# A change to a kernel

A Trainium2 kernel in raw Bass. Each change is traced through the code before it is run; then its result is given, and at the end why.

## The inputs

From the reference program:

~~~python
D_MODEL = 1024
BATCH = 1
SEQ = 256
DEPTH = 1
DA_HEADS = 8
DA_HEAD_DIM = 64
DA_V_DIM = 2 * DA_HEAD_DIM
DA_QK_W = DA_HEADS * 2 * DA_HEAD_DIM
DA_V_W = DA_HEADS * DA_V_DIM
Q_BLOCK = 128
DIL_PAIRS = ((128, 1), (512, 4), (2048, 16))
DIL_HEADS_PER_GROUP = 4
DIL_HEADS = DIL_HEADS_PER_GROUP * len(DIL_PAIRS)
DIL_HEAD_DIM = 64
DIL_W = DIL_HEADS * DIL_HEAD_DIM
DIL_OUT_W = DIL_HEADS_PER_GROUP * DIL_HEAD_DIM
N_BRANCH = 2
IN_COLS = 2 * DA_QK_W + DA_V_W + 3 * DIL_W + N_BRANCH * D_MODEL
ROPE_THETA = 500000.0
ROT_DIM = 16
D_FF = 2816
EPS = 1e-6
NEG = -1e30
N_META = 16
D_HY = 512
HY_GROUPS = 8
HY_SHORT = 3
HY_EMB = 33
HY_BANDS = (HY_EMB - 1) // 2
HY_FFN = 64
HY_TARGET = 1e-2
HY_DECAY_HI = 0.3
HY_DECAY_LO = 1.5
D_RG = 1024
RG_HEADS = 8
RG_HEAD_DIM = D_RG // RG_HEADS
RG_CONV = 4
RG_C = 8.0
PEER_HEADS = 8
N_KEYS = 128
N_EXPERTS = N_KEYS * N_KEYS
D_KEY = 256
D_HALF = D_KEY // 2
PEER_TOPK = 16
PEER_CHUNK = 16
D_IN = 3 * D_HY + 2 * D_RG + 2 * D_MODEL
def setup_inputs(seed=0):
    out = dict(first_inputs(seed))
    for name, value in second_inputs(seed + 1).items():
        if name != "x":
            out[name + "_2"] = value
    return out
def setup_inputs(seed=0):
    import zlib
    import numpy as np
    out = dict(_drawn_inputs(seed))
    spreads = {}
    factors = {'g_final_2': 8.287,
     'g_mix_2': 2.815,
     'b_gate_2': 7.675,
     'hy_conv_b_2': 2.895,
     'hy_b1_2': 2.889,
     'hy_freq_2': 8.0,
     'rg_gate_b_2': 27.47,
     'g_ffn_2': 30.728,
     'rg_conv_b_2': 6.03}
    for name, (base, spread) in spreads.items():
        noise = np.random.default_rng([zlib.crc32(name.encode()), seed]).standard_normal(out[name].shape)
        drawn = base * np.exp(spread * noise) if base else spread * noise
        out[name] = __import__('jax').numpy.asarray(drawn.astype(out[name].dtype))
    for name, factor in factors.items():
        out[name] = (out[name] * factor).astype(out[name].dtype)
    return out
~~~

## The kernel

This version passes the check below. Parts that the changes do not touch are left out, as marked.

~~~python
import math
from contextlib import ExitStack
import numpy as np
import concourse.bass as bass
from concourse import mybir
F32 = mybir.dt.float32
F32R = mybir.dt.float32r
I32 = mybir.dt.int32
U32 = mybir.dt.uint32
ALU = mybir.AluOpType
ACT = mybir.ActivationFunctionType
AX = mybir.AxisListType
P = 128
D = 1024
KT = D // P
T = 256
NM = 16
L = T + NM
FF = 2816
FT = FF // P
EPS = 1e-6
DA_H = 8
# ... lines 23 to 52 left out
    by, hi, lo, before = [], [], [], []
# ... lines 54 to 74 left out
COLUMNS = [
    ("g_pre_ffn1", 8), ("g_post_ffn1", 8), ("g_pre_mix", 8), ("g_post_mix", 8), ("g_pre_ffn2", 8),
    ("g_post_ffn2", 8), ("g_mix_2", 8), ("g_ffn_2", 8), ("g_final_2", 8), ("g_subln", 1),
# ... lines 78 to 86 left out
LT = [(0, P), (P, P), (2 * P, NM)]
# ... lines 88 to 95 left out
def build(nc, x_d, meta_d, pos_d, stream_d, cols_d, w1_d, w2_d, w3_d, zt_d, decay_d, dft_d, idft_d, mask_d, sq_d, keys_d, out_d):
    with ExitStack() as ctx:
        place = {}
        def sb(name, shape, dt=F32):
            place[name] = -(-nc.sbuf_base // 32) * 32
            return ctx.enter_context(nc.sbuf_tensor(name, shape, dt))
        def over(name, under, at, shape):
            return nc.alloc_sbuf_tensor_at(name, shape, dtype=F32R, offset=place[under] + 4 * at)
        def sem(name):
            return ctx.enter_context(nc.semaphore(name))
        ring = sb("ring", [P, NS, CW])
        x = sb("x", [P, KT, L])
        h = sb("h", [P, KT, L])
        sq = sb("sq", [P, KT, L])
# ... lines 110 to 117 stand in the diff
        HI_AT = NK * T - NW * CW
        main_hi = over("main_hi", "arena", HI_AT, [P, NW, CW])
        ring_lo = over("ring_lo", "ring", 0, [P, NS, CW])
        h_parts = over("h_hi", "sq", 0, [P, KT, L]), over("h_lo", "h", 0, [P, KT, L])
        oa_parts = over("oa_parts", "arena", 9472, [P, 2, DA_H, T])
        ffn_part = over("ffn_part", "arena", 9472 + 2 * DA_H * T, [P, 2, 2, T])
# ... lines 124 to 127 left out
        ps = ctx.enter_context(nc.psum_tensor("ps", [P, 8, 512], F32))
# ... lines 129 to 131 left out
            def take(self, *shape):
                n = int(np.prod(shape))
                piece = self.base[:, self.at:self.at + n]
                self.at += n
                assert self.at <= self.base.shape[1], (self.at, self.base.shape)
                if len(shape) == 2:
                    piece = piece.rearrange("p (a b) -> p a b", a=shape[0])
                if len(shape) == 3:
                    piece = piece.rearrange("p (a b c) -> p a b c", a=shape[0], b=shape[1])
                return piece
        def col(name, n=0):
            at = COL[name] + n
            return cols[:, at:at + 1]
# ... lines 145 to 178 left out
        da_at, ot = s.take(2, 2 * T), s.take(DA_H, T)
        dl_p, dl_pt = [s.take(3, 2, T)], s.take(3, 2, T)
        dl_p.append(Space(da_p.rearrange("p a b c -> p (a b c)")).take(3, 2, T))
        assert s.at <= HI_AT
# ... lines 183 to 189 stand in the diff
        r_g = [s.take(RT, L), s.take(RT, T)]
        i_g = [s.take(RT, L), s.take(RT, T)]
        m_g = [s.take(RT, L), s.take(RT, T)]
        hu = s.take(12, L)
# ... lines 194 to 229 left out
        loaded_vec = sem("loaded_vec")
        loaded_const = sem("loaded_const")
        loaded_x = sem("loaded_x")
        iota_ready = sem("iota_ready")
# ... lines 234 to 239 stand in the diff
        rope_arg, rope_sin = sem("rope_arg"), sem("rope_sin")
        silu_ready, act_ready = sem("silu_ready"), sem("act_ready")
        act_gated, act_hi = sem("act_gated"), sem("act_hi")
        raw_copied, swapped, qk_ready = sem("raw_copied"), sem("swapped"), sem("qk_ready")
# ... lines 244 to 248 left out
        sub_sq, sub_sum, sub_var, sub_std, oa_ready = sem("sub_sq"), sem("sub_sum"), sem("sub_var"), sem("sub_std"), sem("oa_ready")
# ... lines 250 to 258 left out
        cv_ready, ce_ready, ew_ready, ew_turned, ewt_ready = (
            sem("cv_ready"), sem("ce_ready"), sem("ew_ready"), sem("ew_turned"), sem("ewt_ready"))
        ab_raw, ab_ready, g_token, g_copied, g_gated = sem("ab_raw"), sem("ab_ready"), sem("g_token"), sem("g_copied"), sem("g_gated")
        gelu_ready, peer_act = sem("gelu_ready"), sem("peer_act")
        stored = sem("stored")
# ... lines 264 to 269 stand in the diff
            return ps[:, (4, 5, 0, 1, 2, 3)[n % 6], :]
        def real(buf, k):
            return buf[:, k, NM:L]
        def ffn_up(base, j):
            return base + (1 if j == 0 else 3 * j)
# ... lines 275 to 292 left out
        def gl_tile(pe, tile, m):
            pe.wait_ge(in2_copied, 5 * RT + RT + m - 1)
            tile(START["gl"] + m, ps[:, 4 + m % 2, 0:T], lambda k: (h_parts[0][:, k, NM:L], h_parts[1][:, k, NM:L])).then_inc(chunk_done, 1)
        block = ctx.enter_context(nc.Block())
        @block.sync
        def _(sp):
            sp.dma_start(x[:, :, NM:L], x_d).then_inc(loaded_x, 16)
# ... lines 300 to 309 left out
            sp.wait_ge(h_ready, 8 * 6)
            sp.dma_start(out_d, h[:, :, NM:L]).then_inc(stored, 16)
# ... lines 312 to 355 left out
        def _(act_e):
            steps = [0]
            def link(ins):
                steps[0] += 1
                ins.then_inc(act_step, 1)
                act_e.wait_ge(act_step, steps[0])
            A = nc.scalar.activation
# ... lines 363 to 365 left out
            def squares(n, src, w, ready=None):
                if n:
                    act_e.wait_ge(ssq_ready, n)
                for k in range(KT):
                    if ready is not None:
                        act_e.wait_ge(x_ready, ready + k + 1)
# ... lines 372 to 378 stand in the diff
                    act_e.wait_ge(chunk_done, later(BEFORE[c] + 1, i, step))
                A(hi_part(c), ring[:, c % NS, :], ACT.Copy).then_inc(hi_ready, 1)
            todo = [0]
            def hi_to(c):
# ... lines 383 to 386 left out
            def input_hi(ready, w=T):
                for k in range(KT):
                    act_e.wait_ge(h_ready, ready + k + 1)
                    A(h_parts[0][:, k, L - w:L], h[:, k, L - w:L], ACT.Copy).then_inc(h_hi, 1)
# ... lines 391 to 396 left out
            act_e.dma_start(x[:, :, 0:NM], meta_d).then_inc(loaded_const, 16)
# ... lines 398 to 405 left out
            A(rope_s, ang, ACT.Sin).then_inc(rope_sin, 1)
            A(rope_c, angq, ACT.Sin).then_inc(rope_sin, 1)
            def ffn(f, base):
                def one(done, buf):
                    act_e.wait_ge(chunk_done, done)
                    A(silu[:, buf, :], ps[:, 4 + buf, 0:T], ACT.Silu).then_inc(silu_ready, 1)
# ... lines 412 to 430 left out
            squares(1, acc, T)
# ... lines 432 to 437 left out
            def between(n):
                if n == 0:
                    act_e.wait_ge(lam_sum, 1)
                    A(small[:, 4:6], ps[:, 0, 0:2], ACT.Exp).then_inc(lam_exp, 1)
                    act_e.wait_ge(lam_e, 1)
                    A(small[:, 16:32], small[:, 32:48], ACT.Exp, scale=-1.0).then_inc(lam_exp, 1)
                if n in (3, 6):
                    act_e.wait_ge(flt_arg, n // 3)
                    A(hdn[0:FW, :], arg[0:FW, :], ACT.Sin).then_inc(flt_sin, 1)
            for n in range(28):
# ... lines 448 to 450 left out
                A(raw[:, n % 2, :], ps[:, 4 + n % 2, 0:T], ACT.Copy).then_inc(raw_copied, 1)
# ... lines 452 to 455 left out
            for b in range(4):
                A(va[:, b // 2, (b % 2) * 512:(b % 2 + 1) * 512], ps[:, b, :], ACT.Copy).then_inc(v_copied, 1)
            hi_to(START["gates"] + 2)
            def da_exps(hd):
# ... lines 460 to 462 left out
                for c in range(2):
                    for q in range(2):
                        A(da_p[:, hd % 2, 2 * c + q, :], ps[:, 2 * (hd % 2) + c, q * T:(q + 1) * T], ACT.Exp,
                          bias=small[:, 64 + 8 * (hd % 2) + 2 * c + q:65 + 8 * (hd % 2) + 2 * c + q], scale=DH ** -0.5,
                          accum_out=small[:, 80 + 8 * (hd % 2) + 2 * c + q:81 + 8 * (hd % 2) + 2 * c + q]).then_inc(da_exp, 1)
            def gate_copy(n):
                act_e.wait_ge(chunk_done, START["gates"] + n + 1)
                A(sg[:, n, :], gate_bank(n), ACT.Copy).then_inc(gate_copied, 1)
                hi_to(START["gates"] + n + 3)
            da_exps(0)
            for hd in range(DA_H):
                if hd + 1 < DA_H:
                    da_exps(hd + 1)
                gate_copy(hd)
# ... lines 477 to 479 left out
                A(da_at[:, hd % 2, :], ps[:, 6, :], ACT.Copy).then_inc(da_tcopied, 1)
            def dl_exps(j):
                act_e.wait_ge(dl_nbias, j + 1)
                o = 98 + 10 * (j % 2)
                for q in range(2):
                    A(dl_p[j % 2][:, :, q, :], dl_p[j % 2][:, :, q, :], ACT.Exp, bias=small[:, o + 2 + q:o + 3 + q], scale=DH ** -0.5,
                      accum_out=small[:, o + 6 + q:o + 7 + q]).then_inc(dl_exp, 1)
            dl_exps(0)
            gate_copy(DA_H)
            for j in range(DIL_H):
# ... lines 490 to 492 left out
                if j >= 1:
                    act_e.wait_ge(dl_out, j)
                A(dl_pt[:, :, :, :].rearrange("p a b c -> p a (b c)"), ps[:, 3:6, :], ACT.Copy).then_inc(dl_tcopied, 1)
                gate_copy(DA_H + 1 + j)
# ... lines 497 to 507 stand in the diff
                A(oa_parts[:, 0, hd, :], oa[:, hd, :], ACT.Copy).then_inc(oa_hi, 1)
            act_e.wait_ge(gate_copied, 2 * KT)
            A(sg[:, :, :], sg[:, :, :], ACT.Sigmoid).then_inc(sg_ready, 1)
            for n in range(KT):
                hi_to(START["proj_a"] + n + 3)
                act_e.wait_ge(merged_ready, n + 1)
                A(merged_parts[:, 0, n, :], merged[:, n, :], ACT.Copy).then_inc(merged_hi, 1)
            hi_to(START["ffn2"] + 1)
            act_e.wait_ge(chunk_done, START["ffn2"])
            squares(3, acc, T)
# ... lines 518 to 525 left out
            squares(5, acc, T)
# ... lines 527 to 533 left out
            for n in range(RT):
                act_e.wait_ge(chunk_done, START["rgx"] + n + 1)
                A(rgx[:, n, :], ps[:, 4 + n % 2, 0:L], ACT.Copy).then_inc(in2_copied, 1)
                hi_to(START["rgx"] + n + 3)
            hi_to(START["rgg"] + 1)
            for d in range(2):
                w = L if d == 0 else T
                for g, buf in ((0, r_g), (1, i_g)):
                    for t in range(RT):
                        n = (2 * d + g) * RT + t
                        act_e.wait_ge(rg_gated, n + 1)
                        A(buf[d][:, t, :], ps[:, 6 + n % 2, 0:w], ACT.Sigmoid, bias=col("rg_gate_b_2", n)).then_inc(in2_copied, 1)
                    if d == 0 and g == 0:
                        hi_to(START["rgg"] + 2)
            for n in range(3):
                act_e.wait_ge(vt_turned, n + 1)
                A(vt(n)[0:LT[n][1], :], ps[0:LT[n][1], n, :], ACT.Copy).then_inc(vt_ready, 1)
            act_e.wait_ge(sp_ready, 2)
            act_e.wait_ge(in2_copied, RT + 4 * RT)
            for d in range(2):
                for t in range(RT):
                    A(m_g[d][:, t, :], r_g[d][:, t, :], ACT.Tanh, scale=small[:, 160 + 8 * d + t:161 + 8 * d + t]).then_inc(rg_tanh, 1)
            act_e.wait_ge(rg_tanh, 2 * RT)
            def rgg_gelu(n):
                act_e.wait_ge(chunk_done, START["rgg"] + n + 1)
                A(gg[:, n, :], ps[:, 4 + n % 2, 0:T], ACT.Gelu_apprx_tanh).then_inc(in2_copied, 1)
                hi_to(START["rgg"] + n + 3)
            for d in range(2):
                rgg_gelu(2 * d)
                rgg_gelu(2 * d + 1)
                for t in range(RT):
                    A(r_g[d][:, t, :], r_g[d][:, t, :], ACT.Exp, scale=small[:, 176 + 8 * d + t:177 + 8 * d + t]).then_inc(decay_ready, 1)
            for n in range(4, RT):
                rgg_gelu(n)
            for d in range(2):
                act_e.wait_ge(rg_den, d + 1)
                A(m_g[d][:, :, :], m_g[d][:, :, :], ACT.Sqrt).then_inc(rg_sqrt, 1)
            for n in range(16):
                act_e.wait_ge(chunk_done, START["gl"] + n + 1)
                A(sgl[:, n, :], ps[:, 4 + n % 2, 0:T], ACT.Sigmoid, bias=col("b_gate_2", n)).then_inc(in2_copied, 1)
# ... lines 574 to 576 left out
            A(gg_parts[:, 0, :, :], gg[:, :, :], ACT.Copy).then_inc(gg_hi, 1)
            hi_to(START["rgout"] + 2)
            for n in range(KT):
                hi_to(START["rgout"] + n + 3)
                act_e.wait_ge(merged2_ready, n + 1)
                A(merged2_parts[:, 0, n, :], merged2[:, n, :], ACT.Copy).then_inc(merged2_hi, 1)
# ... lines 583 to 589 left out
            def scores_out(g):
                for t in range(2):
                    act_e.wait_ge(sc_out, 2 * g + t + 1)
                    A(sc[:, t, 4 * g:4 * g + 4, :].rearrange("p a b -> p (a b)"), ps[:, 2 * t + g % 2, :], ACT.Copy).then_inc(sc_copied, 1)
            for n in range(16):
                act_e.wait_ge(chunk_done, START["wq"] + n + 1)
                A(pq[:, n, :], ps[:, 4 + n % 2, 0:T], ACT.Copy).then_inc(pq_copied, 1)
# ... lines 597 to 601 left out
            def ahead(e, dst, i=0, step=0):
                n = base + e + 1
                act_e.wait_ge(chunk_done, i * step + n if step else n)
                A(dst, ps[:, 4 + e % 2, 0:T], ACT.Gelu_apprx_tanh).then_inc(gelu_ready, 1)
# ... lines 606 to 612 left out
            A(ew[:, 2, :, :], ew[:, 2, :, :], ACT.Exp).then_inc(ce_ready, 1)
            for e in range(NA - 6, NA):
                ahead(e, gates_all[:, e, :])
            def weigh(q, i=0, step=0):
                act_e.wait_ge(ab_raw, i * step + (q + 1) if step else q + 1)
                for m in range(4):
                    t = 4 * q + m
                    g = gt[:, bass.ds(i * (4 * step) + t, 1)] if step else gt[:, t:t + 1]
                    ins = A(sel_a[:, q % 4, m, :], sel_a[:, q % 4, m, :], ACT.Copy, scale=g)
                ins.then_inc(ab_ready, 1)
            def gates_out(q, i=0, step=0):
                act_e.wait_ge(g_token, i * step + (q + 1) if step else q + 1)
                t = bass.ds(i * (4 * step) + 4 * q, 4) if step else slice(4 * q, 4 * q + 4)
                A(gates_all[:, NA:NK, t], ps[:, 4 + q % 4, :].rearrange("p (t e) -> p e t", t=4)[:, NA:NK, :], ACT.Copy).then_inc(g_copied, 1)
# ... lines 627 to 642 left out
            def expert(done, buf):
                act_e.wait_ge(chunk_done, done)
                A(ge_p[:, buf, :], ps[:, 4 + buf, 0:T], ACT.Gelu_apprx_tanh).then_inc(gelu_ready, 1)
# ... lines 646 to 658 left out
        def _(dve):
            steps = [0]
            V = nc.vector
            def link(ins):
                steps[0] += 1
                ins.then_inc(dve_step, 1)
                dve.wait_ge(dve_step, steps[0])
# ... lines 666 to 683 stand in the diff
                        V.tensor_tensor(real(x, k - 1), real(x, k - 1), h[:, k - 1, 0:T], ALU.add).then_inc(x_ready, 1)
            def reduce_angle(a, q):
                link(V.tensor_scalar(q, a, 1.0 / TWO_PI, ROUND, ALU.mult, ALU.add))
                link(V.tensor_scalar(q, q, -ROUND, None, ALU.add))
                link(V.scalar_tensor_tensor(a, q, -PI1, a, ALU.mult, ALU.add))
                link(V.scalar_tensor_tensor(a, q, -PI2, a, ALU.mult, ALU.add))
                link(V.scalar_tensor_tensor(a, q, -PI3, a, ALU.mult, ALU.add))
                return V.tensor_scalar(a, a, PI_IN, -PI_IN, ALU.min, ALU.max)
            def split_gated(buf, src, split, n):
                dve.wait_ge(act_gated, n)
                V.tensor_copy(split[0][:, buf, :], src[:, buf, :]).then_inc(act_hi, 1)
                dve.wait_ge(act_hi, n)
                return V.tensor_tensor(split[1][:, buf, :], src[:, buf, :], split[0][:, buf, :].bitcast(F32), ALU.subtract)
# ... lines 697 to 710 left out
            link(V.tensor_scalar(ang, ang, col("rope_inv"), None, ALU.mult))
            link(reduce_angle(ang, angq))
            link(V.scalar_tensor_tensor(angq, ang, -1.0, ang, ALU.mult, ALU.min))
            link(V.tensor_scalar(angq, angq, math.pi / 2, None, ALU.add))
            V.tensor_scalar(ang, ang, col("rope_sign"), None, ALU.mult).then_inc(rope_arg, 2)
            for n in (1, 2):
                V.tensor_tensor(small[:, n - 1:n], col(f"lambda_q{n}"), col(f"lambda_k{n}"), ALU.mult).then_inc(lam_prod, 1)
# ... lines 718 to 737 left out
            def between(n):
                if n in (1, 4):
# ... lines 740 to 744 left out
                    link(V.tensor_scalar(arg[0:FW, :], ps[0:FW, 1, 0:L], cols[0:FW, b:b + 1], cols[0:FW, at:at + 1], ALU.add, ALU.mult))
                    reduce_angle(arg[0:FW, :], turn[0:FW, :]).then_inc(flt_arg, 1)
                if n in (7, 10, 13):
                    m = (n - 7) // 3
                    tn = LT[m][1]
                    dve.wait_ge(flt_pe, 3 + m)
                    for d in range(2):
                        link(V.tensor_tensor(kfb[0:tn, d, :], ps[0:tn, 1 + d, :], decay[0:tn, m, d, :], ALU.mult))
                    V.tensor_tensor(ksum[0:tn, m, :], kfb[0:tn, 0, :], kfb[0:tn, 1, :], ALU.add).then_inc(flt_k, 1)
                    V.tensor_tensor(kdif[0:tn, m, :], kfb[0:tn, 0, :], kfb[0:tn, 1, :], ALU.subtract).then_inc(flt_k, 1)
                    dve.wait_ge(flt_k, 2 * m + 2)
                if n in (16, 19, 22):
                    m = (n - 16) // 3
                    fn = LT[m][1]
# ... lines 759 to 761 left out
                if n == 25:
                    dve.wait_ge(lam_exp, 2)
                    link(V.tensor_tensor(small[:, 6:7], small[:, 5:6], small[:, 4:5], ALU.subtract))
                    link(V.tensor_scalar(small[:, 7:8], small[:, 6:7], -LAMBDA_INIT, None, ALU.add))
                    e, w, w2s, pl = small[:, 16:32], small[:, 112:128], small[:, 128:144], small[:, 144:160]
                    link(V.tensor_scalar(w, e, 2.0, None, ALU.add))
                    link(V.reciprocal(w, w))
                    link(V.tensor_tensor(w, w, e, ALU.mult))
                    link(V.tensor_tensor(w2s, w, w, ALU.mult))
                    link(V.tensor_scalar(pl, w2s, 1.0 / 17, 1.0 / 15, ALU.mult, ALU.add))
                    for odd in (13, 11, 9, 7, 5, 3, 1):
                        link(V.tensor_tensor(pl, pl, w2s, ALU.mult))
                        link(V.tensor_scalar(pl, pl, 1.0 / odd, None, ALU.add))
                    link(V.tensor_tensor(pl, pl, w, ALU.mult))
                    link(V.tensor_scalar(w, lam, -1.0, 0.0, ALU.mult, ALU.max))
                    link(V.scalar_tensor_tensor(pl, pl, 2.0, w, ALU.mult, ALU.add))
# ... lines 778 to 780 left out
            for n in range(28):
# ... lines 782 to 784 left out
                V.tensor_tensor(qk[:, n, :], rot[:, 0, :], rot[:, 1, :], ALU.add).then_inc(qk_ready, 1)
# ... lines 786 to 796 left out
            def da_mix(hd):
                dve.wait_ge(da_exp, 4 * (hd + 1))
                o = 80 + 8 * (hd % 2)
                link(V.reciprocal(small[:, o:o + 4], small[:, o:o + 4]))
# ... lines 801 to 803 left out
                for q in range(2):
                    link(V.tensor_scalar(da_t[:, q, :], da_p[:, hd % 2, 2 + q, :], small[:, o + 2 + q:o + 3 + q], None, ALU.mult))
                    V.scalar_tensor_tensor(da_a[:, hd % 2, q, :], da_p[:, hd % 2, q, :], small[:, o + q:o + q + 1], da_t[:, q, :], ALU.mult, ALU.add).then_inc(da_mixed, 1)
            def da_take(hd):
                dve.wait_ge(da_out, hd + 1)
                V.tensor_copy(ot[:, hd, :], ps[:, 7, 0:T]).then_inc(ot_ready, 1)
            da_max(0)
            for hd in range(DA_H):
                if hd + 1 < DA_H:
# ... lines 813 to 816 left out
            dve.wait_ge(da_mixed, 2 * DA_H)
            dve.wait_ge(loaded_mask, 16)
            def dl_max(j):
# ... lines 820 to 823 left out
                for g in range(3):
                    link(V.tensor_tensor(p[:, g, :, :], ps[:, g, :].rearrange("p (q k) -> p q k", q=2), mask[:, g, :, :], ALU.add))
# ... lines 826 to 828 left out
            def dl_probs(j):
                dve.wait_ge(dl_exp, 2 * (j + 1))
                p, o = dl_p[j % 2], 98 + 10 * (j % 2)
                link(V.reciprocal(small[:, o + 8:o + 10], small[:, o + 6:o + 8]))
# ... lines 833 to 839 left out
            da_take(DA_H - 1)
            dl_max(1)
            dl_probs(0)
            for j in range(DIL_H):
                if j + 1 < DIL_H:
                    dl_probs(j + 1)
                dl_take(j)
                if j + 2 < DIL_H:
# ... lines 848 to 858 stand in the diff
            dve.wait_ge(sg_ready, 1)
            dve.wait_ge(chunk_done, START["proj_a"])
            for n in range(KT):
                dve.wait_ge(chunk_done, START["proj_a"] + n + 1)
                link(V.tensor_tensor(rot[:, 0, :], acc(n), sg[:, 8 + n, :], ALU.mult))
                link(V.tensor_tensor(rot[:, 1, :], ps[:, 4 + n % 2, 0:T], sg[:, n, :], ALU.mult))
                V.tensor_tensor(merged[:, n, :], rot[:, 0, :], rot[:, 1, :], ALU.add).then_inc(merged_ready, 1)
                dve.wait_ge(merged_ready, n + 1)
                if n:
                    dve.wait_ge(merged_hi, n)
                    low_part(merged_parts, merged, n - 1).then_inc(merged_lo, 1)
            dve.wait_ge(merged_hi, KT)
            low_part(merged_parts, merged, KT - 1).then_inc(merged_lo, 1)
# ... lines 872 to 878 left out
            for n in range(RT):
                dve.wait_ge(in2_copied, n + 1)
                for d in range(2):
                    w = [col("rg_conv_w_2", (4 * d + j) * RT + n) for j in range(4)]
                    dst = xc[d][:, n, :]
                    src = rgx[:, n, :] if d == 0 else rgx[:, n, NM:L]
                    link(V.tensor_scalar(dst, src, w[0], col("rg_conv_b_2", d * RT + n), ALU.mult, ALU.add))
                    for j in range(1, 4):
                        if d == 0:
                            link(V.scalar_tensor_tensor(dst[:, j:L], rgx[:, n, 0:L - j], w[j], dst[:, j:L], ALU.mult, ALU.add))
                        else:
                            ins = V.scalar_tensor_tensor(dst[:, 0:T - j], rgx[:, n, NM + j:L], w[j], dst[:, 0:T - j], ALU.mult, ALU.add)
# ... lines 891 to 893 left out
            for n in range(12):
                dve.wait_ge(chunk_done, START["hyena"] + n + 1)
                src = hyena_bank(n)
                part = (2, 1, 0)[n // 4] * HYT + n % 4
                w = [col("hy_conv_w_2", j * 12 + part) for j in range(3)]
                link(V.tensor_scalar(hu[:, n, :], src[:, 0:L], w[1], col("hy_conv_b_2", part), ALU.mult, ALU.add))
                link(V.scalar_tensor_tensor(hu[:, n, 1:L], src[:, 0:L - 1], w[0], hu[:, n, 1:L], ALU.mult, ALU.add))
                V.scalar_tensor_tensor(hu[:, n, 0:L - 1], src[:, 1:L], w[2], hu[:, n, 0:L - 1], ALU.mult, ALU.add).then_inc(hy_conv, 1)
# ... lines 902 to 904 left out
            for d in range(2):
                dve.wait_ge(rg_tanh, RT * (d + 1))
                den = i_tmp(d)
                link(V.tensor_scalar(den, m_g[d][:, :, :], 1.0, None, ALU.add))
                link(V.reciprocal(den, den))
# ... lines 910 to 912 left out
            for d in range(2):
# ... lines 914 to 918 left out
                for t in range(RT):
# ... lines 920 to 922 left out
                    link(V.tensor_tensor_scan(o, a, b, 0.0, ALU.mult, ALU.add))
            link(V.tensor_tensor(m_g[1][:, :, :], m_g[1][:, :, :], m_g[0][:, :, NM:L], ALU.add))
            dve.wait_ge(in2_copied, RT + 4 * RT + RT)
            V.tensor_tensor(gg[:, :, :], gg[:, :, :], m_g[1][:, :, :], ALU.mult).then_inc(rg_ready, 1)
            for n, (f0, fn) in enumerate(LT):
# ... lines 928 to 934 left out
                V.tensor_tensor(ys[0:fn, n, 1, :], ys[0:fn, n, 1, :], tmp_spec(fn, 1), ALU.add).then_inc(ys_ready, 1)
                dve.wait_ge(ys_ready, 2 * n + 2)
            for c in range(HYT):
                dve.wait_ge(conv_out, c + 1)
                link(V.scalar_tensor_tensor(hu[:, 4 + c, 0:T], hu[:, c, NM:L], col("hy_skip_2", c), ps[:, 2 + c % 2, 0:T], ALU.mult, ALU.add))
                V.tensor_tensor(hu[:, 4 + c, 0:T], hu[:, 4 + c, 0:T], hu[:, 8 + c, NM:L], ALU.mult).then_inc(hy_ready, 1)
# ... lines 941 to 943 left out
            for n in range(KT):
                dve.wait_ge(chunk_done, START["rgout"] + n + 1)
                link(V.tensor_tensor(tmp_mix(0), acc(n), sgl[:, n, :], ALU.mult))
                link(V.tensor_tensor(tmp_mix(1), ps[:, 4 + n % 2, 0:T], sgl[:, 8 + n, :], ALU.mult))
                V.tensor_tensor(merged2[:, n, :], tmp_mix(0), tmp_mix(1), ALU.add).then_inc(merged2_ready, 1)
# ... lines 949 to 954 left out
            for n in range(KT):
                dve.wait_ge(chunk_done, START["out2"] + n + 1)
                V.tensor_tensor(real(x, n), real(x, n), ps[:, 4 + n % 2, 0:T], ALU.add).then_inc(x_ready, 1)
# ... lines 958 to 973 left out
            for t in range(2):
# ... lines 975 to 981 left out
                V.tensor_tensor(ew[:, 2, t, :].rearrange("p (h k) -> p h k", k=TOPK), cv[:, t, :, :],
                                cv[:, t, :, 0:1].to_broadcast([P, PH, TOPK]), ALU.subtract).then_inc(cv_ready, 1)
# ... lines 984 to 1001 left out
            V.tensor_tensor(wts, wts, small[:, 208:224].unsqueeze(2).to_broadcast([P, 2 * PH, TOPK]), ALU.mult).then_inc(ew_ready, 1)
            for n, dst in enumerate((e1t, e2t, gt)):
                dve.wait_ge(ew_turned, n + 1)
                V.tensor_copy(dst, ps[:, 1 + n, 0:T]).then_inc(ewt_ready, 1)
            dve.wait_ge(ewt_ready, 3)
            def rows(q, i=0, step=0):
                if q >= 4:
                    dve.wait_ge(g_token, i * step + (q - 3) if step else q - 3)
                t = bass.ds(i * (4 * step) + 4 * q, 4) if step else slice(4 * q, 4 * q + 4)
                row = iota.unsqueeze(1).to_broadcast([P, 4, NK])
                V.tensor_tensor(sel_b[:, q % 4, :, :], row, e2t[:, t].unsqueeze(2).to_broadcast([P, 4, NK]), ALU.is_equal)
                V.tensor_tensor(sel_a[:, q % 4, :, :], row, e1t[:, t].unsqueeze(2).to_broadcast([P, 4, NK]), ALU.is_equal).then_inc(ab_raw, 1)
            def gate_first(q, i=0, step=0):
                dve.wait_ge(g_copied, i * step + (q + 1) if step else q + 1)
                t = bass.ds(i * (4 * step) + 4 * q, 4) if step else slice(4 * q, 4 * q + 4)
# ... lines 1017 to 1068 left out
            for n in range(KT):
                V.tensor_tensor(real(x, n), real(x, n), acc(n), ALU.add).then_inc(x_ready, 1)
# ... lines 1071 to 1073 left out
        def _(pe):
            M = nc.tensor.matmul
            def land(c):
                pe.wait_ge(landed[c % NS], 16 * (c // NS + 1))
            def tile_whole(c, out, rhs, nk, slot_cols):
                land(c)
                for k in range(nk):
                    ins = M(out, ring[:, c % NS, slot_cols + k * P:slot_cols + (k + 1) * P], rhs(k), start=(k == 0), stop=(k == nk - 1))
# ... lines 1082 to 1084 left out
            def product(out, c, cols_at, parts, start, stop):
                w_hi, w_lo = hi_part(c)[:, cols_at:cols_at + P], ring_lo[:, c % NS, cols_at:cols_at + P]
                M(out, w_hi, parts[0], start=start, stop=False, skip_group_check=True)
                M(out, w_hi, parts[1], start=False, stop=False, skip_group_check=True)
                return M(out, w_lo, parts[0], start=False, stop=stop, skip_group_check=True)
# ... lines 1090 to 1092 left out
                    if ready:
                        pe.wait_ge(ready[0], ready[1] + k + 1)
                    ins = product(out, c, k * P, parts(k), k == 0, k == KT - 1)
                return ins
            def h_real(k):
# ... lines 1098 to 1110 stand in the diff
                def first(j, buf, i=0, step=0):
                    for half in range(2):
                        c = ffn_up(base, j) - 1 + half
                        low(c, i, step)
# ... lines 1115 to 1119 left out
                def second(j, buf, begin, end, i=0, step=0):
                    c = ffn_down(base, j)
                    low(c, i, step)
                    for t in range(KT):
                        ins = product(acc(t), c, t * P, (ffn_act[0][:, buf, :], ffn_act[1][:, buf, :]), begin and t % 2 == 0, end)
# ... lines 1125 to 1140 left out
            def swap_tile(n):
# ... lines 1142 to 1144 left out
                if n == 0:
                    pe.wait_ge(var_ready, 3)
                M(ps[:, 6 + n % 2, 0:T], swap, raw[:, n % 2, :], start=True, stop=True).then_inc(swapped, 1)
            def between(n):
                if n == 2:
                    pe.wait_ge(loaded_const, 16 * N_CONST)
                    pe.wait_ge(iota_ready, 1)
                    M(ps[0:FW, 1, 0:L], w1[0:2 * HB + 1, :], zt[0:2 * HB + 1, :], start=True, stop=True).then_inc(flt_pe, 1)
                if n == 5:
                    pe.wait_ge(flt_sin, 1)
                    M(ps[0:FW, 1, 0:L], w2[0:FW, :], hdn[0:FW, :], start=True, stop=True).then_inc(flt_pe, 1)
                if n in (8, 11, 14):
                    m = (n - 8) // 3
                    t0, tn = LT[m]
# ... lines 1159 to 1162 left out
                    for d in range(2):
                        ins = M(ps[0:tn, 1 + d, :], hdn[0:FW + 1, t0:t0 + tn], w3[0:FW + 1, d * HY:(d + 1) * HY], start=True, stop=True)
                    ins.then_inc(flt_pe, 1)
                if n in (17, 20, 23):
                    m = (n - 17) // 3
                    f0, fn = LT[m]
                    pe.wait_ge(flt_k, 6 + 2 * m)
                    for d, src in ((0, ksum), (1, kdif)):
                        for k, (t0, tn) in enumerate(LT):
                            ins = M(ps[0:fn, 1 + d, :], dft[0:tn, k, d, f0:f0 + fn], src[0:tn, k, :], start=(k == 0), stop=(k == 2))
                    ins.then_inc(flt_pe, 1)
            pe.wait_ge(lam_prod, 2)
            M(ps[:, 0, 0:2], ones, small[:, 0:2], start=True, stop=True).then_inc(lam_sum, 1)
# ... lines 1176 to 1185 left out
            for name, width, b0 in (("va", D, 0), ("vd", 3 * DIL_H * DH, 4)):
                if b0:
                    pe.wait_ge(qk_ready, 28)
                for k in range(KT):
                    c = START[name] + k
                    low(c)
                    for t in range(2):
                        tokens = slice(NM + t * P, NM + (t + 1) * P)
                        for n in range(2):
                            w = min(512, width - 512 * n)
                            for m, (a, b) in enumerate(((0, hi_part(c)), (0, ring_lo[:, c % NS, :]), (1, hi_part(c)))):
                                ins = M(ps[:, b0 + 2 * t + n, 0:w], h_parts[a][:, k, tokens], b[:, n * 512:n * 512 + w], start=(k == 0 and m == 0), stop=(k == KT - 1 and m == 2))
                    ins.then_inc(chunk_done, 1)
            pe.wait_ge(v_copied, 8)
            def da_score(hd):
                if hd >= 2:
                    pe.wait_ge(da_exp, 4 * (hd - 1))
                for c in range(2):
                    r0 = DH * c
                    for q in range(2):
                        ins = M(ps[:, 2 * (hd % 2) + c, q * T:(q + 1) * T], qk[r0:r0 + DH, hd, q * P:(q + 1) * P], qk[r0:r0 + DH, 8 + hd, :], start=True, stop=True)
                ins.then_inc(da_scores, 1)
            def gate_tile(n):
                if n >= 2:
                    pe.wait_ge(gate_copied, n - 1 if n < DA_H or n >= 14 else n)
                tile(START["gates"] + n, gate_bank(n), h_real).then_inc(chunk_done, 1)
            def da_values(hd):
# ... lines 1213 to 1215 left out
                for kt in range(2):
                    ins = M(ps[:, 7, 0:T], va[:, kt, hd * P:(hd + 1) * P], da_at[:, hd % 2, kt * T:(kt + 1) * T], start=(kt == 0), stop=(kt == 1))
                ins.then_inc(da_out, 1)
            da_score(0)
            for hd in range(DA_H):
                if hd + 1 < DA_H:
# ... lines 1222 to 1226 left out
                for kt in range(2):
                    for q in range(2):
                        ins = nc.tensor.transpose(ps[:, 6, kt * T + q * P:kt * T + (q + 1) * P], da_a[:, hd % 2, q, kt * P:(kt + 1) * P], ident)
                ins.then_inc(da_turned, 1)
            def dl_score(j):
# ... lines 1232 to 1234 left out
                for g in range(3):
                    n = (DIL_H * g + j) // 2
                    for q in range(2):
                        ins = M(ps[:, g, q * T:(q + 1) * T], qk[r0:r0 + DH, 16 + n, q * P:(q + 1) * P], qk[r0:r0 + DH, 22 + n, :], start=True, stop=True)
                ins.then_inc(dl_scores, 1)
            dl_score(0)
            da_values(DA_H - 1)
            gate_tile(DA_H)
            pe.wait_ge(ot_ready, DA_H)
            for j in range(DIL_H):
# ... lines 1245 to 1248 left out
                for g in range(3):
                    for kt in range(2):
                        for q in range(2):
                            ins = nc.tensor.transpose(ps[:, 3 + g, kt * T + q * P:kt * T + (q + 1) * P], dl_p[j % 2][:, g, q, kt * P:(kt + 1) * P], ident)
                ins.then_inc(dl_turned, 1)
                gate_tile(DA_H + 1 + j)
# ... lines 1255 to 1257 left out
                for n in range(6):
                    g, kt = n // 2, n % 2
                    at = (DIL_H * g + j) * DH
                    ins = M(ps[r0:r0 + DH, 7, 0:T], vd[:, kt, at:at + DH], dl_pt[:, g, kt, :], start=(n == 0), stop=(n == 5))
# ... lines 1262 to 1275 stand in the diff
                if n % 4 == 3:
                    ins.then_inc(chunk_done, 1)
            for n in range(KT):
                if n >= 2:
                    pe.wait_ge(merged_ready, n - 1)
                tile(START["proj_a"] + n, ps[:, 4 + n % 2, 0:T], lambda k: (oa_parts[:, 0, k, :], oa_parts[:, 1, k, :]), (oa_lo, 0) if n == 0 else None).then_inc(chunk_done, 1)
            pe.wait_ge(merged_ready, KT)
            for n in range(KT):
                tile(START["out1"] + n, acc(n), lambda k: (merged_parts[:, 0, k, :], merged_parts[:, 1, k, :]), (merged_lo, 0) if n == 0 else None).then_inc(chunk_done, 1)
# ... lines 1285 to 1299 left out
            pe.wait_ge(var_ready, 7)
            for d in range(2):
                w = L if d == 0 else T
                for g in range(2):
                    c = START["rggate"] + 2 * d + g
                    land(c)
                    for t in range(RT):
# ... lines 1307 to 1309 left out
                        M(ps[:, 6 + n % 2, 0:w], ring[:, c % NS, t * P:(t + 1) * P], xc[d][:, t, :], start=True, stop=True).then_inc(rg_gated, 1)
# ... lines 1311 to 1313 left out
            for n, (t0, tn) in enumerate(LT):
                for c in range(HYT):
                    ins = nc.tensor.transpose(ps[0:tn, n, c * P:(c + 1) * P], hu[:, c, t0:t0 + tn], ident)
# ... lines 1317 to 1323 left out
            for n, (f0, fn) in enumerate(LT):
                if n:
                    pe.wait_ge(ys_ready, 2 * n)
                for d in range(2):
                    for m, (t0, tn) in enumerate(LT):
                        ins = M(ps[0:fn, d, :], dft[0:tn, m, d, f0:f0 + fn], vt(m)[0:tn, :], start=(m == 0), stop=(m == 2))
# ... lines 1330 to 1337 left out
            for c in range(HYT):
                if c >= 2:
                    pe.wait_ge(hy_ready, c - 1)
                for n, (f0, fn) in enumerate(LT):
                    for d in range(2):
                        ins = M(ps[:, 2 + c % 2, 0:T], ys[0:fn, n, d, c * P:(c + 1) * P], idft[0:fn, n, d, :], start=(n == 0 and d == 0), stop=(n == 2 and d == 1))
                ins.then_inc(conv_out, 1)
            pe.wait_ge(hy_ready, HYT)
            for n in range(KT):
                ins = tile_whole(START["hyout"] + n // 2, acc(n), lambda k: hu[:, 4 + k, 0:T], 4, (n % 2) * 4 * P)
# ... lines 1348 to 1362 left out
            def key_scores(n):
# ... lines 1364 to 1369 left out
                for t in range(2):
                    ins = M(ps[:, 2 * t + g % 2, (n % 4) * P:(n % 4 + 1) * P], pq[:, n, t * P:(t + 1) * P], keys[:, n, :], start=True, stop=True)
# ... lines 1372 to 1477 left out
def _columns(i):
# ... lines 1479 to 1485 left out
    for name, n in COLUMNS:
        a = table[name] if name in table else np.asarray(i[name])
        width = min(P, a.size // n)
# ... lines 1489 to 1497 left out
def _constants():
# ... lines 1499 to 1521 left out
    sq = np.stack([np.eye(P, dtype=f32), swap, np.ones((P, P), f32)], 1)
# ... lines 1523 to 1547 left out
~~~

## The check

Each version is built for the chip and then run in the instruction-level simulator with its race detector on. The run must end, and the outputs must be finite and agree with the reference within bounds. A version can fail by a data race, a semaphore race, a deadlock, NaN or inf, wrong values, a read of memory that it has not written, or a refusal by the build. The simulator fills memory that was never written with NaN and refuses most reads of bytes that still belong to an earlier tile. The race detector takes semaphore waits and drains, with what follows from them, as order. Queue order serves between TensorE's matmuls and transposes, except in the row-tile case below; on another engine it does not order a compute instruction's write after an earlier compute instruction's read, whatever the distance. It also counts as data races, when nothing orders them, two engines on one PSUM bank and 32-partition quadrant, reads included; two matmuls from different row tiles of one tiling mode into one bank and quadrant; and two Pool instructions in which different Q7 cores both read or both write the same 16 partitions, the cores being counted from each operand's start partition. A wait on an engine's compute instruction covers its earlier compute instructions. Most reads of SBUF or PSUM bytes last written under another tensor's name are refused, padding included.

## Change 1, to the kernel above

~~~diff
--- before.py
+++ after.py
@@ -110,8 +110,10 @@
         cols = sb("cols", [P, N_COLS])
         square = sb("square", [P, 3, P])
         ident, swap, ones = square[:, 0, :], square[:, 1, :], square[:, 2, :]
-        stat = sb("stat", [P, 2, L])
-        var, std, rstd = stat[:, 0, :], stat[:, 0, :], stat[:, 1, :]
+        stat = sb("stat", [P, 2, 32])
+        rstd_out = sb("rstd_out", [P, T])
+        root_t, rstd_t = stat[:, 0, 0:3], stat[:, 1, 0:3]
+        sub_root_t, sub_rstd_t = stat[:, 0, 16:32], stat[:, 1, 16:32]
         small = sb("small", [P, 256])
         arena = sb("arena", [P, NK * T])
         aux = sb("aux", [P, 6240])
@@ -183,7 +185,9 @@
         odt = arena[:, 2 * T:4 * T].rearrange("p (a b) -> p a b", a=2)
         ffn_act = ffn_part[:, 0, :, :], ffn_part[:, 1, :, :]
         s = Space(arena, first + 4 * T)
-        oa, srstd, merged = s.take(DA_H, T), s.take(DA_H, T), s.take(KT, T)
+        oa = s.take(DA_H, T)
+        s.take(DA_H, T)
+        merged = s.take(KT, T)
         s = Space(arena)
         rgx = s.take(RT, L)
         xc = [s.take(RT, L), s.take(RT, T)]
@@ -234,6 +238,8 @@
         dve_step = sem("dve_step")
         act_step = sem("act_step")
         sq_ready, ssq_ready, var_ready, std_ready = sem("sq_ready"), sem("ssq_ready"), sem("var_ready"), sem("std_ready")
+        rstd_ready, rstd_spread = sem("rstd_ready"), sem("rstd_spread")
+        sub_rstd, sub_spread = sem("sub_rstd"), sem("sub_spread")
         h_ready, x_ready = sem("h_ready"), sem("x_ready")
         flt_pe, flt_arg, flt_sin, flt_k = sem("flt_pe"), sem("flt_arg"), sem("flt_sin"), sem("flt_k")
         lam_prod, lam_sum, lam_exp = sem("lam_prod"), sem("lam_sum"), sem("lam_exp")
@@ -264,6 +270,10 @@
         N_CONST = 8
         def acc(n):
             return ps[:, n // 2, (n % 2) * T:(n % 2 + 1) * T]
+        def token_tiles(w):
+            return ((P, slice(0, 2)), (NM, slice(2, 3)))[:1 if w == T else 2]
+        def rstd(w):
+            return ps[:, 7, 0:w]
         def gate_bank(n):
             return ps[:, 4 + n % 2 if n < DA_H else 7 if n == 14 else 6, 0:T]
         def hyena_bank(n):
@@ -372,7 +382,9 @@
                     A(sq[:, k, 0:w], src(k), ACT.Square).then_inc(sq_ready, 1)
             def root(n, w):
                 act_e.wait_ge(var_ready, n + 1)
-                A(std[:, 0:w], var[:, 0:w], ACT.Sqrt).then_inc(std_ready, 1)
+                for p, c in token_tiles(w):
+                    ins = A(root_t[0:p, c], root_t[0:p, c], ACT.Sqrt)
+                ins.then_inc(std_ready, 1)
             def hi(c, i=0, step=0):
                 act_e.wait_ge(landed[c % NS], later(16 * (c // NS + 1), i, step // NS * 16))
                 if BEFORE[c] is not None:
@@ -497,11 +509,10 @@
             for hd in range(DA_H):
                 act_e.wait_ge(ot_ready, hd + 1)
                 A(merged[:, hd, :], ot[:, hd, :], ACT.Square).then_inc(sub_sq, 1)
-            gate_copy(13)
-            gate_copy(14)
             act_e.wait_ge(sub_var, 1)
-            A(srstd[:, :, :], srstd[:, :, :], ACT.Sqrt).then_inc(sub_std, 1)
-            gate_copy(15)
+            A(sub_root_t, sub_root_t, ACT.Sqrt).then_inc(sub_std, 1)
+            for n in range(13, 16):
+                gate_copy(n)
             hi_to(START["proj_a"] + 2)
             for hd in range(DA_H):
                 act_e.wait_ge(oa_ready, hd + 1)
@@ -666,18 +677,24 @@
             def mean_square(n, w, width=D, half=False):
                 dve.wait_ge(ssq_ready, n + 1)
                 f = 4.0 if half else 1.0
-                V.tensor_scalar(var[:, 0:w], ps[:, 6, 0:w], f / width, f * EPS, ALU.mult, ALU.add).then_inc(var_ready, 1)
+                for p, c in token_tiles(w):
+                    ins = V.tensor_scalar(root_t[0:p, c], ps[0:p, 6, c], f / width, f * EPS, ALU.mult, ALU.add)
+                ins.then_inc(var_ready, 1)
                 dve.wait_ge(std_ready, n + 1)
-                link(V.reciprocal(rstd[:, 0:w], std[:, 0:w]))
+                for p, c in token_tiles(w):
+                    ins = V.reciprocal(rstd_t[0:p, c], root_t[0:p, c])
+                ins.then_inc(rstd_ready, 1)
+                dve.wait_ge(rstd_spread, n + 1)
             def norm_in(n, name, src, dst, w):
                 mean_square(n, w)
                 for k in range(KT):
-                    V.scalar_tensor_tensor(dst(k), src(k), col(name, k), rstd[:, 0:w], ALU.mult, ALU.mult).then_inc(h_ready, 1)
+                    V.scalar_tensor_tensor(dst(k), src(k), col(name, k), rstd(w), ALU.mult, ALU.mult).then_inc(h_ready, 1)
             def norm_out(n, name, half):
                 mean_square(n, T, half=half)
+                link(V.tensor_copy(rstd_out[:], rstd(T)))
                 for k in range(KT + 1):
                     if k < KT:
-                        V.scalar_tensor_tensor(h[:, k, 0:T], acc(k), col(name, k), rstd[:, 0:T], ALU.mult, ALU.mult).then_inc(dve_step, 1)
+                        V.scalar_tensor_tensor(h[:, k, 0:T], acc(k), col(name, k), rstd_out[:], ALU.mult, ALU.mult).then_inc(dve_step, 1)
                         steps[0] += 1
                     if k:
                         dve.wait_ge(dve_step, steps[0] - (k < KT))
@@ -848,11 +865,12 @@
                     dl_max(j + 2)
             dve.wait_ge(sub_sum, 1)
             f = (1.0 - LAMBDA_INIT) ** -2
-            V.tensor_scalar(srstd[:, :, :], ps[:, 0:4, :].rearrange("p b (n t) -> p (b n) t", t=T), f / P, f * EPS, ALU.mult, ALU.add).then_inc(sub_var, 1)
+            V.tensor_scalar(sub_root_t, ps[:, 0, 0:2 * DA_H], f / P, f * EPS, ALU.mult, ALU.add).then_inc(sub_var, 1)
             dve.wait_ge(sub_std, 1)
-            link(V.reciprocal(srstd[:, :, :], srstd[:, :, :]))
+            V.reciprocal(sub_rstd_t, sub_root_t).then_inc(sub_rstd, 1)
             for hd in range(DA_H):
-                V.scalar_tensor_tensor(oa[:, hd, :], ot[:, hd, :], col("g_subln"), srstd[:, hd, :], ALU.mult, ALU.mult).then_inc(oa_ready, 1)
+                dve.wait_ge(sub_spread, hd // 2 + 1)
+                V.scalar_tensor_tensor(oa[:, hd, :], ot[:, hd, :], col("g_subln"), acc(hd), ALU.mult, ALU.mult).then_inc(oa_ready, 1)
             for hd in range(DA_H):
                 dve.wait_ge(oa_hi, hd + 1)
                 low_part(oa_parts, oa, hd).then_inc(oa_lo, 1)
@@ -1098,13 +1116,21 @@
                 return h_parts[0][:, k, NM:L], h_parts[1][:, k, NM:L]
             def h_all(k):
                 return h_parts[0][:, k, :], h_parts[1][:, k, :]
+            def spread(out, column, tn):
+                return M(out, column.to_broadcast([tn, P]), ident[0:tn, 0:tn], start=True, stop=True)
             def sums(n, w):
                 if n:
                     pe.wait_ge(var_ready, n)
+                tiles = LT[0:2] if w == T else LT
                 for k in range(KT):
                     pe.wait_ge(sq_ready, KT * n + k + 1)
-                    ins = M(ps[:, 6, 0:w], ones, sq[:, k, 0:w], start=(k == 0), stop=(k == KT - 1))
+                    for t, (t0, tn) in enumerate(tiles):
+                        ins = M(ps[0:tn, 6, t:t + 1], sq[:, k, t0:t0 + tn], ones[:, 0:1], start=(k == 0 and t == 0), stop=(k == KT - 1), skip_group_check=True)
                 ins.then_inc(ssq_ready, 1)
+                pe.wait_ge(rstd_ready, n + 1)
+                for t, (t0, tn) in enumerate(tiles):
+                    ins = spread(ps[:, 7, t0:t0 + tn], rstd_t[0:tn, t:t + 1], tn)
+                ins.then_inc(rstd_spread, 1)
             pe.wait_ge(loaded_vec, 16 * 3)
             sums(0, T)
             def ffn(f, base):
@@ -1262,14 +1288,23 @@
                 ins.then_inc(dl_out, 1)
             for hd in range(DA_H):
                 pe.wait_ge(sub_sq, hd + 1)
-                ins = M(acc(hd), ones, merged[:, hd, :], start=True, stop=True)
+                for t in range(2):
+                    c = 2 * hd + t
+                    ins = M(ps[:, 0, c:c + 1], merged[:, hd, t * P:(t + 1) * P], ones[:, 0:1], start=True, stop=True)
             ins.then_inc(sub_sum, 1)
             gate_tile(13)
+            pe.wait_ge(sub_rstd, 1)
+            for hd in range(DA_H):
+                for t in range(2):
+                    c = 2 * hd + t
+                    ins = spread(acc(hd)[:, t * P:(t + 1) * P], sub_rstd_t[:, c:c + 1], P)
+                if hd % 2:
+                    ins.then_inc(sub_spread, 1)
             pe.wait_ge(od_ready, DIL_H)
             gate_tile(14)
             gate_tile(15)
             pe.wait_ge(od_ready, DIL_H)
-            pe.wait_ge(sub_var, 1)
+            pe.wait_ge(oa_ready, DA_H)
             for n in range(KT):
                 c = START["proj_b"] + n // 4
                 ins = tile_whole(c, acc(n), lambda k: odt[:, k, :], 2, (n % 4) * 2 * P)
~~~

### Trace

1. The hunks, in order.
 - `stat` shrinks to [P,2,32]; `rstd_out` [P,T] is new; `root_t`, `rstd_t`, `sub_root_t`, `sub_rstd_t` are views of `stat`.
 - `srstd` loses its name, but its `s.take(DA_H, T)` stays as a hole.
 - Four semaphores are new: `rstd_ready`, `rstd_spread`, `sub_rstd`, `sub_spread`.
 - `token_tiles` and `rstd(w)` (bank 7) are new.
 - ACT `root` works on token columns; gate copies 13 to 15 move after the sub-norm Sqrt.
 - DVE `mean_square`, `norm_in`, `norm_out` and the sub-norm are rewritten.
 - PE gets `spread`, transposed `sums` (bank 6 columns, then bank 7), and a sub-norm through bank 0 columns and `acc(hd)`. The wait on `sub_var` becomes one on `oa_ready`.

2. Space and overlays. `stat` was 2*272*4 = 2176 bytes; it is now 256, plus 1024 for `rstd_out`, so usage falls. All are multiples of 32, and `over` computes offsets from `place`, so overlays move with their hosts. The hole keeps `merged` at its old address.

3. Arithmetic of `sums`. The stationary operand is `sq[:, k, t0:t0+tn]`, K=128, M=tn; the moving one is `ones[:, 0:1]`. The output at [token, t] is the sum over partitions, accumulated over k. For w=L, `LT` gives 128, 128, 16; columns 0, 1, 2. `token_tiles` reads 128 partitions of columns 0:2 and 16 of column 2, exactly what was written.
 Does `start=(k == 0 and t == 0)` suffice? By the Trainium skill's PSUM page, the flag clears bits over the whole bank in the quadrants written, here all four. At k=0, t=1 and t=2 find clear bits and overwrite; k=1..7 add. A start on t=1 would have cleared column 0's bits, and none is given. Closed.

4. Arithmetic of `spread`. lhsT is [tn,128] with every column equal to the rstd column; rhs is `ident[0:tn, 0:tn]`. out[m,n] = rstd[n] on all 128 partitions. Three writes cover 0:128, 128:256, 256:272 of bank 7. Each has start and stop; clearing bits keeps data, so earlier pieces survive. The stationary step of 0 lies along the free dimension; partitions still come from dim 0.
 The K=16 piece uses another row extent than the K=128 ones. Is that a row-tile collision? The two are different tiling extents, not two row tiles of one mode; queue order on TensorE serves.

5. Operand legality on DVE. `norm_in` reads `src(k)` and `rstd(w)` in PSUM. The src arguments are in unseen lines; `squares` for the input norms waits on `x_ready`, which fits x in SBUF. `norm_out` has `acc(k)` in PSUM, and two PSUM tensor inputs would be read wrongly; `V.tensor_copy(rstd_out[:], rstd(T))` moves the factor to SBUF first. The sub-norm takes `ot` (SBUF) and `acc(hd)` (PSUM), so one PSUM tensor. Closed.

6. Handshake of one norm, n=0, w=T. PE: 16 matmuls, `ssq_ready`=1, then waits `rstd_ready`>=1. DVE: one tensor_scalar, `var_ready`=1. ACT: Sqrt in place, `std_ready`=1. DVE: reciprocal, `rstd_ready`=1, waits `rstd_spread`>=1. PE: two spreads, `rstd_spread`=1. At n=6 with w=L (if that is the wide one) two DVE and two ACT instructions run but only the last increments, so counts stay one per norm; `pe.wait_ge(var_ready, 7)` still means norm 6. A wait on the last covers the earlier one.

7. Reuse of the small buffers at n+1. `root_t` is rewritten by DVE after its own reciprocal read it: the wait on `rstd_spread` follows PE's wait on `rstd_ready`, which follows that reciprocal. ACT's access was waited through `std_ready`. `rstd_t` was read by PE before `rstd_spread`. `rstd_out` is rewritten only after the previous loop's k=KT trip, where `steps[0] - (k < KT)` subtracts 0, so all its readers were waited. The copy is wrapped in `link`. Closed.

8. Bank 6. The next `sums` waits `var_ready` n, which covers both DVE reads. The second wait, `rstd_ready`, is later still.

9. Bank 7 before a spread. Could another reader be in flight? DVE reads of bank 7 precede the reciprocal that increments `rstd_ready`, so PE's wait covers them. ACT reads: `gate_copy(14)` is passed on through `gate_copied`, the Sigmoid and `sg_ready`; the rg Sigmoids through `in2_copied`, on which DVE waits; `gates_out` through `g_copied`, awaited in `gate_first`. All reach DVE before the next norm.

10. Bank 7 after a spread. Does PE overwrite it while `norm_in` still reads? `swap_tile(1)` writes bank 7 and waits visibly only `var_ready` 3 at n=0, which comes before the spread now. But it needs `raw`, from ACT after a qk tile, whose eight k steps need all of h; the last h is DVE's last `norm_in` read of bank 7. The unseen wait lines of `swap_tile` carry `raw_copied`. The rg gates write bank 7 at n=1, after `xc`, itself from `rgx` tiles that need all h. After `norm_out`, the next `sums` waits on squares of x, later than the copy. Closed.

11. The sub-norm sums. PE writes `ps[:, 0, c:c+1]`, c=0..15, each start and stop, data kept. Earlier readers of bank 0 are `dl_max` on DVE; the j=3 transposes need the probabilities made after it. DVE reads 16 columns and writes `sub_root_t`; c=2*hd+t is used the same way in the spread. Scale f/P with P=128 is unchanged.

12. The sub-norm spread. PE waits `sub_rstd`, after DVE's bank 0 read. Heads 0 and 1 fill bank 0, then `sub_spread`=1; hd=7 gives 4. DVE hd=0 and 1 wait 1, hd=2 waits 2, hd=7 waits 4. So DVE reads bank 0 only once both halves are written, while PE is in bank 1. Banks 1 to 3 earlier held dl scores and transposes; bank 3's ACT copy precedes the `dl_pt` matmuls.

13. Deadlock from the moved gate copies? `gate_tile(13)` waits `gate_copied` 13; copies 0..7, 8, 9..12 make 13 before the squares. Its hi chunk: `gate_copy(12)` calls `hi_to(START["gates"] + 15)`, and starting from +2 each copy adds one, so 13 and 14 are ready under either bound convention. ACT then waits `sub_var`, which needs `sub_sum`, issued before tile 13. Sqrt, reciprocal, spreads follow with no gate copy in the chain. Tile 14 waits 13; tile 15 waits 14, met by `gate_copy(13)` after tile 13. `oa_ready` depends only on `sub_spread`, and ACT's `oa_hi` comes later. No cycle.

14. `proj_b` writes banks 0 to 3 after `oa_ready` 8, which covers every DVE read of `acc(hd)`; the removed `sub_var` wait is implied by it.

15. Deadlock from PE now blocking inside `sums`? Apart from the `lam_sum` matmul, which ACT awaits only in `between(0)`, after that norm's `root`, PE's next printed work needs h or x from the same norm. Whether an unseen ACT line between `squares` and `root` waits on later PE work is not printed.

16. First reads. `ident` and `ones` share `square`; `_constants` stacks them as one array. Its DMA line is left out, yet `sums(0)` already reads `ones`. No new byte is read before its writer.

17. Weighing. No fault was found. The riskiest access is DVE's `norm_in` read of bank 7 against the next PE write there; the full-h dependence of the tiles closes it, with `oa_ready` doing the same for banks 0 to 3. The forecast is a pass, with some doubt left to the unseen ACT and load lines.

Verdict before the run: it passes the check (chance of passing: 84 in 100).

### Result

The version passed the check.

## Why change 1 passed

A near version deadlocked:

~~~text
DeadlockException: Deadlock detected!
simulate(): machine quiescent with 57 timeline(s) still parked — deadlock:
  core 0 I-11499: parked on SemWait { wait: SyncWait { sync_type: semaphore, id: 106, ant_name: Some("chunk_done"), wait_mode: sem_ge_reg, wait_value: None, wait_reg: Some("SP_tmp_116") }, receive_overhead_ns: 0 }
  core 0 I-1227: parked on SemWait { wait: SyncWait { sync_type: semaphore, id: 106, ant_name: Some("chunk_done"), wait_mode: sem_ge_imm, wait_value: Some(125), wait_reg: None }, receive_overhead_ns: 8 }
[cut]
~~~

From that version to this one:

~~~diff
--- before.py
+++ after.py
@@ -510,9 +510,8 @@
                 act_e.wait_ge(ot_ready, hd + 1)
                 A(merged[:, hd, :], ot[:, hd, :], ACT.Square).then_inc(sub_sq, 1)
-            gate_copy(13)
-            gate_copy(14)
             act_e.wait_ge(sub_var, 1)
             A(sub_root_t, sub_root_t, ACT.Sqrt).then_inc(sub_std, 1)
-            gate_copy(15)
+            for n in range(13, 16):
+                gate_copy(n)
             hi_to(START["proj_a"] + 2)
             for hd in range(DA_H):
~~~

The place most easily broken is the sub-norm handshake, since the change makes TensorE wait `pe.wait_ge(sub_rstd, 1)` between `gate_tile(13)` and `gate_tile(14)`. `sub_rstd` comes from the reciprocal on DVE, which waits `sub_std`, which ACT raises with `A(sub_root_t, sub_root_t, ACT.Sqrt)`. ACT must therefore reach that Sqrt without needing tile 14.

Here it does: `gate_copy(13)` to `gate_copy(15)` come after the Sqrt, and `sub_sum` is issued before tile 13, so nothing in the chain depends on a later tile.

The near version kept `gate_copy(14)` before the Sqrt. That copy waits `chunk_done` for `START["gates"] + 15`, which only `gate_tile(14)` can supply. TensorE stood at `sub_rstd`, so each side waited for the other. The message fits: I-1227 is parked on `chunk_done` at 125, likely this copy, though `START["gates"]` is not printed and the engine is not named.

In the kernel before change 1 the same early copies were safe because TensorE had no wait on the sub-norm between tiles 13 and 14; its `sub_var` wait stood after tile 15. The deciding rule is a cycle of semaphore waits through three in-order instruction streams, TensorE to DVE to ACT and back to TensorE; it comes from the code, and the message shows the deadlock.

On a chip. No chip run of this version is shown, and a pass in the simulator leaves that open.

The trace in hindsight. Step 13 decided it: it set the moved gate copies against `pe.wait_ge(sub_rstd, 1)` and found "no gate copy in the chain". Its counts hold: 13 copies precede the squares, and tiles 13, 14 and 15 wait for `gate_copied` 13, 13 and 14.

Step 1 has one false phrase, "gate copies 13 to 15 move after the sub-norm Sqrt": only 13 and 14 move, as `gate_copy(15)` already followed the Sqrt.

Steps 5, 10, 15 and 16 lean partly on left-out lines. The pass settles, for the simulator, step 15's doubt about unseen ACT waits and step 16's about the load.

To carry over. When a change makes one engine wait in mid-sequence for a result that passes through another engine, check that the other engine's earlier waits, here the gate copies before the Sqrt, need nothing the first engine issues after its new wait.
